# A change to a kernel

A Trainium2 kernel in raw Bass for eight cores. Each change is traced through the code before it is run; then its result is given, and at the end why.

## The inputs

From the reference program:

~~~python
D_MODEL = 1024
BATCH = 8
SEQ = 4096
DEPTH = 1
CHUNK = 64
Q_BLOCK = 128
MIX_WIDTH = D_MODEL
GLA_WIDTH = MIX_WIDTH // 2
DSA_WIDTH = MIX_WIDTH - GLA_WIDTH
GLA_HEADS = 4
GLA_DV = GLA_WIDTH // GLA_HEADS
GLA_DK = GLA_DV // 2
GLA_QK = GLA_HEADS * GLA_DK
GLA_LOWRANK = 16
GLA_TAU = 16.0
DSA_HEADS = 8
DSA_DH = DSA_WIDTH // DSA_HEADS
IDX_HEADS = 8
IDX_DIM = 64
TOPK_MAX = 256
D_FF = 2816
LN_EPS = 1e-5
RMS_EPS = 1e-6
DEEPNORM_ALPHA = (2.0 * DEPTH) ** 0.25
DEEPNORM_BETA = (8.0 * DEPTH) ** -0.25
IN_SPLITS = (GLA_QK, GLA_QK, GLA_WIDTH, GLA_WIDTH, GLA_LOWRANK,
             DSA_WIDTH, DSA_WIDTH, DSA_WIDTH, IDX_HEADS * IDX_DIM, IDX_DIM, IDX_HEADS)
IN_TOTAL = 2 * GLA_QK + 2 * GLA_WIDTH + GLA_LOWRANK + 3 * DSA_WIDTH + IDX_HEADS * IDX_DIM + IDX_DIM + IDX_HEADS
def setup_inputs(seed: int = 0) -> dict:
    key = jax.random.key(seed)
    ks = jax.random.split(key, 17)
    nrm = lambda k, shape, fan_in, gain=1.0: jax.random.normal(k, shape, jnp.float32) * (gain * fan_in ** -0.5)
    return {
        "x": jax.random.normal(ks[0], (BATCH, SEQ, D_MODEL), jnp.float32),
        "w_in": nrm(ks[1], (DEPTH, D_MODEL, IN_TOTAL), D_MODEL),
        "w_gla_a2": nrm(ks[2], (DEPTH, GLA_LOWRANK, GLA_QK), GLA_LOWRANK),
        "b_gla_a": 0.1 * jax.random.normal(ks[3], (DEPTH, GLA_QK), jnp.float32),
        "gla_norm_g": 1.0 + 0.02 * jax.random.normal(ks[4], (DEPTH, GLA_DV), jnp.float32),
        "w_out": nrm(ks[5], (DEPTH, MIX_WIDTH, D_MODEL), MIX_WIDTH, DEEPNORM_BETA),
        "ffn1_w_gu": nrm(ks[6], (DEPTH, D_MODEL, 2 * D_FF), D_MODEL),
        "ffn1_w_down": nrm(ks[7], (DEPTH, D_FF, D_MODEL), D_FF, DEEPNORM_BETA),
        "ffn2_w_gu": nrm(ks[8], (DEPTH, D_MODEL, 2 * D_FF), D_MODEL),
        "ffn2_w_down": nrm(ks[9], (DEPTH, D_FF, D_MODEL), D_FF, DEEPNORM_BETA),
        "ln1_g": 1.0 + 0.02 * jax.random.normal(ks[10], (DEPTH, D_MODEL), jnp.float32),
        "ln1_b": 0.02 * jax.random.normal(ks[11], (DEPTH, D_MODEL), jnp.float32),
        "ln2_g": 1.0 + 0.02 * jax.random.normal(ks[12], (DEPTH, D_MODEL), jnp.float32),
        "ln2_b": 0.02 * jax.random.normal(ks[13], (DEPTH, D_MODEL), jnp.float32),
        "ln3_g": 1.0 + 0.02 * jax.random.normal(ks[14], (DEPTH, D_MODEL), jnp.float32),
        "ln3_b": 0.02 * jax.random.normal(ks[15], (DEPTH, D_MODEL), jnp.float32),
    }
~~~

## The kernel

This version passes the check below. Parts that the changes do not touch are left out, as marked.

~~~python
from contextlib import ExitStack
import numpy as np
import concourse.bass as bass
import concourse.mybir as mybir
from concourse.alu_op_type import AluOpType as ALU
from concourse.bass_utils import run_bass_kernel_spmd
F32 = mybir.dt.float32
BF16 = mybir.dt.bfloat16
AF = mybir.ActivationFunctionType
AX = mybir.AxisListType
D = 1024
DFF = 2816
NFC = 22
SEQ = 4096
NCORES = 8
STK = 512
ALPHA = 2.0 ** 0.25
C_FFN = 0.25 / ALPHA
C_MIX = 1.0 / ALPHA
EPS_LN = 1e-5 / (ALPHA * ALPHA)
RMS_EPS = 1e-6
C_IDX = (64.0 ** -0.5) * (8.0 ** -0.5)
NEG = -30000.0
KIT = 12
TOPK = 256
RING = 3
NCV = 8
O_G1, O_D1, O_PJ, O_WO, O_G2, O_D2 = 0, 22, 34, 50, 54, 76
NCH = 88
MM_FFN = 22 * 16 + 2 * 88
MM_XT = 8
CF_ID = 0
CF_TRIN = 128
CF_CM = 256
CF_WA2 = 384
CF_BA = 640
CF_GN = 896
CF_P2 = 1024
CF_SEL = 1056
CF_GRP = 1184
CF_LNC = 1188
NCF = 1188 + 32
FILLS = [("ik", 7, 1, 0), ("iq0", 1, 1, 0), ("iq1", 2, 0, 1), ("iq2", 0, 1, 0), ("iq3", 7, 0, 1), ("iw", 1, 0, 1),
# ... lines 44 to 50 left out
FIX = {f[0]: n for n, f in enumerate(FILLS)}
CA = [sum(f[2] for f in FILLS[:n + 1]) for n in range(len(FILLS))]
CV = [sum(f[3] for f in FILLS[:n + 1]) for n in range(len(FILLS))]
TA, TV = CA[-1], CV[-1]
CHUNK_OF = {"ga": 0, "ik": 0, "iq": 1, "iw": 3, "dq": 4, "dk": 6, "gq": 8, "gk": 9, "gv": 10, "gg": 12, "dv": 14}
CHUNK_END = ["ik", "iq1", "iq3", "iw", "dq1", "dq3", "dk1", "dk3", "gq1", "gk1", None, "gv3", None, "gg3", None, "dv3"]
def build(T):
    NST = T // STK
    NQB = T // 128
    nc = bass.Bass("TRN2", target_bir_lowering=False, dynamic_dma_scratch_size=4096)
    x_d = nc.dram_tensor("x", [T, D], F32, kind="ExternalInput").ap()
    ws_d = nc.dram_tensor("ws", [NCH, 128, 2048], F32, kind="ExternalInput").ap()
    cf_d = nc.dram_tensor("cf", [128, NCF], F32, kind="ExternalInput").ap()
    lnp_d = nc.dram_tensor("lnp", [6, 128, D], F32, kind="ExternalInput").ap()
    out_d = nc.dram_tensor("out", [T, D], F32, kind="ExternalOutput").ap()
    wb_d = nc.dram_tensor("wb", [NCH, 128, 2048], BF16, kind="Internal").ap()
    hs_d = nc.dram_tensor("hs", [2, 4, 128, D], F32, kind="Internal").ap()
    es = ExitStack()
    def sb(name, shape, dt):
        return es.enter_context(nc.sbuf_tensor("sb_" + name, shape, dt))
    def sem(name):
        return es.enter_context(nc.semaphore(name))
# ... lines 73 to 77 left out
    xTs = [sb("xT0", [128, 8, STK], BF16), sb("xT1", [128, 8, STK], BF16)]
    aT = sb("aT", [128, NFC, STK], BF16)
    acc = sb("acc", [128, 4096], F32)
    qi = sb("qi", [128, 16, 4, 32], BF16)
    qT = sb("qT", [128, 4, STK], BF16)
    rhb = sb("rhb", [128, 8, 512], BF16)
    gub = sb("gub", [128, 2048], F32)
    gb = sb("gb", [128, 2, D], F32)
    omx = sb("omx", [128, 512], BF16)
    cf = sb("cf", [128, NCF], F32)
    identb = sb("identb", [128, 128], BF16)
    qgbd = sb("qgbd", [128, 2, 4, 256], BF16)
    kvm = sb("kvm", [128, 4096], BF16)
    atp = sb("atp", [128, 2048], BF16)
    gsil = sb("gsil", [128, 4, 512], BF16)
    Sst = sb("Sst", [128, 2, 128], F32)
    Sbt = sb("Sbt", [128, 4, 2, 128], BF16)
    wabs = sb("wabs", [128, 4, 2, 4], F32)
    wsgn = sb("wsgn", [128, 4, 2, 4], F32)
    Ssg = sb("Ssg", [128, 32, 32], BF16)
    small = sb("small", [128, 224], F32)
    kgT = kvm[:, 0:1024].rearrange("p (a t) -> p a t", a=2)
    ktok = kvm[:, 1024:2048].rearrange("p (t f) -> p t f", t=4)
    vg = kvm[:, 2048:4096].rearrange("p (t f) -> p t f", t=4)
    mb = kvm
    ATt = atp[:, :].rearrange("p (t f) -> p t f", t=4)
    PT = atp[:, :].rearrange("p (u f) -> p u f", u=2)
    junk = rhb[:, :, :].rearrange("p a t -> p (a t)")
    seg8 = junk[:, 0:512].bitcast(F32).rearrange("p (g e) -> p g e", g=32)
    th = [gub[:, 0:512], gub[:, 512:1024]]
    uc = [gub[:, 1024:1536], gub[:, 1536:2048]]
    xs = gub[:, :].bitcast(BF16).rearrange("p (t d) -> p t d", t=4)
    gaT = acc[:, 0:512]
    E1 = acc[:, 0:1024].rearrange("p (a t) -> p a t", a=2)
    E2 = acc[:, 1024:2048].rearrange("p (a t) -> p a t", a=2)
    spt = acc[:, 2048:3072].rearrange("p (a f) -> p a f", a=4)
    wgrp = acc[:, 3072:3200].rearrange("p (t h g) -> p t h g", t=4, h=8)
    identf = cf[:, CF_ID:CF_ID + 128]
    trin = cf[:, CF_TRIN:CF_TRIN + 128]
    cmask = cf[:, CF_CM:CF_CM + 128]
    wa2p = cf[:, CF_WA2:CF_WA2 + 256]
    ba_b = cf[:, CF_BA:CF_BA + 256]
    gn = cf[:, CF_GN:CF_GN + 128]
    pow2 = cf[:, CF_P2:CF_P2 + KIT + 1]
    one = cf[:, CF_P2:CF_P2 + 1]
    selm = cf[:, CF_SEL:CF_SEL + 128]
    grpm = cf[:, CF_GRP:CF_GRP + 4]
    lncol = cf[:, CF_LNC:CF_LNC + 32].rearrange("p (k j c) -> p k j c", k=2, j=2)
    def sm(a, b):
        return small[:, a:b]
    lnst, lnmv = sm(0, 48), sm(48, 56).rearrange("p (t j) -> p t j", t=4)
    lnvr, lnrs, lnnm = sm(56, 60), sm(60, 64), sm(64, 68)
    mhalf = sm(68, 84)
    gss, grs = sm(84, 100), sm(100, 116)
    rden = sm(116, 124)
    dlast = sm(124, 140).rearrange("p (b a t) -> p b a t", b=2, a=2)
    tauc = sm(140, 141)
    psum = es.enter_context(nc.psum_tensor("ps", [128, 4096], F32))
    ps = [psum[:, i * 512:(i + 1) * 512] for i in range(8)]
    d_cf = sem("d_cf")
    d_cv = [sem("d_cv%d" % i) for i in range(NCV)]
    d_w = [sem("d_w%d" % i) for i in range(RING)]
    d_xs = sem("d_xs")
    d_ld = [sem("d_ld%d" % i) for i in range(4)]
    d_st = [sem("d_st%d" % i) for i in range(4)]
    d_gb = sem("d_gb")
    p_tr, p_g, p_u, p_dc, p_dn = sem("p_tr"), sem("p_g"), sem("p_u"), sem("p_dc"), sem("p_dn")
    p_pj, p_ph, p_ga, p_gate, p_dec = sem("p_pj"), sem("p_ph"), sem("p_ga"), sem("p_gate"), sem("p_dec")
    p_gA, p_gI, p_go, p_gt = sem("p_gA"), sem("p_gI"), sem("p_go"), sem("p_gt")
    p_sc, p_hs, p_mk, p_lg, p_pv, p_om, p_wo = (sem("p_sc"), sem("p_hs"), sem("p_mk"), sem("p_lg"), sem("p_pv"),
                                                 sem("p_om"), sem("p_wo"))
    a_self = sem("a_self")
    a_xT, a_th, a_uc, a_nrm = sem("a_xT"), sem("a_th"), sem("a_uc"), sem("a_nrm")
    a_pj, a_gg, a_gaT, a_dln, a_dE = sem("a_pj"), sem("a_gg"), sem("a_gaT"), sem("a_dln"), sem("a_dE")
    a_Sb, a_sq, a_gT = sem("a_Sb"), sem("a_sq"), sem("a_gT")
    a_rel, a_acc, a_exp, a_omT = sem("a_rel"), sem("a_acc"), sem("a_exp"), sem("a_omT")
    v_self = sem("v_self")
    v_id, v_xT, v_t, v_res, v_var, v_nmr = sem("v_id"), sem("v_xT"), sem("v_t"), sem("v_res"), sem("v_var"), sem("v_nmr")
    v_pj, v_dadd = sem("v_pj"), sem("v_dadd")
    v_AT, v_Ss, v_gss, v_og = sem("v_AT"), sem("v_Ss"), sem("v_gss"), sem("v_og")
    v_sg, v_rel, v_mask, v_om, v_wo = sem("v_sg"), sem("v_rel"), sem("v_mask"), sem("v_om"), sem("v_wo")
    l_init, l_ln, l_g, l_gs, l_aT, l_rs, l_gp = (sem("l_init"), sem("l_ln"), sem("l_g"), sem("l_gs"), sem("l_aT"),
                                                 sem("l_rs"), sem("l_gp"))
    block = es.enter_context(nc.Block())
    SLOTS = range(-1, NST + 1)
    def has_dsa(s):
        return 0 <= s < NST
    def ffns(s):
        return ([(s - 1, 1)] if s >= 1 else []) + ([(s + 1, 0)] if s + 1 < NST else [])
    FNO, LNO, TRO, LDO, STO, W = {}, {}, {}, {}, {}, []
    for s_ in SLOTS:
        if has_dsa(s_):
            W += [("p", s_, o, O_PJ + o) for o in range(16)]
        if s_ >= 1:
            W += [("w", s_ - 1, o, O_WO + o) for o in range(4)]
            LNO[s_ - 1, 1] = len(LNO)
            TRO["y", s_ - 1] = len(TRO)
            LDO["h", s_ - 1] = len(LDO)
        for s2, k_ in ffns(s_):
            if k_ == 0:
                TRO["x", s2] = len(TRO)
                LDO["x", s2] = len(LDO)
            W += [("f", len(FNO), o, (O_G2 if k_ else O_G1) + o) for o in range(34)]
            FNO[s2, k_] = len(FNO)
            LNO[s2, 2 * k_] = len(LNO)
            if k_ == 0:
# ... lines 184 to 187 left out
    FIRST = {}
    for w_ in W:
        FIRST.setdefault(w_[3], len(FIRST))
    CAST = sorted(FIRST, key=lambda c: FIRST[c])
    WPOS = {w_[:3]: j_ for j_, w_ in enumerate(W)}
    def rows(d, s):
        return d[s * STK:(s + 1) * STK, :].rearrange("(a p) d -> a p d", p=128)
    def n_rel(qb):
        return sum(4 * (q // 4 + 1) for q in range(qb))
    def n_kt(qb):
        return sum(q // 4 + 1 for q in range(qb))
    def n_kb(qb):
        return sum(q + 1 for q in range(qb))
# ... lines 201 to 205 left out
        def slack(t):
            n = (4 * s + t + 2) * 128
            v = 2.8 * (s + 1) + 14 * (n * 1.04e-3 + 0.8) + (12 if t < 0 else 2)
            p = 1.75 * (s + 1) + (0.9 * (4 * s + t + 1) if t >= 0 else 6)
            return max(0, (v - p) / 0.25)
# ... lines 211 to 247 left out
    def events(s):
        ev, at = [], 0
        for n, (s2, k) in enumerate(ffns(s)):
# ... lines 251 to 257 left out
            for dh in range(2):
                ev += [(at + 352 + 88 * (dh + 1), "ev", (s2, k), 4 * dh + t4) for t4 in range(4)]
            at += MM_FFN
            ev += [(at, "st", (s2, k), 0), (at + 24, "rs", (s2, k), 0), (at + 28, "nm", (s2, k), 0),
                   (at + 32, "nr", (s2, k), 0), (at + 40, "gb", (s2, k), 0)]
        return sorted(ev, key=lambda e: e[0])
    def due(s):
        us, ev = units(s), events(s)
        out, at, j = [], 0, 0
        for i, u in enumerate(us):
            at += u[3]
            here = []
            while j < len(ev) and (ev[j][0] <= at or i == len(us) - 1):
                here.append(ev[j][1:])
                j += 1
            out.append(here)
        return out
    def fill_wait(e, s, n):
        if FILLS[n][2]:
            e.wait_ge(a_pj, s * TA + CA[n])
        if FILLS[n][3]:
            e.wait_ge(v_pj, s * TV + CV[n])
    def fill_before(n):
        for m in range(n - 1, -1, -1):
            if FILLS[m][1] == FILLS[n][1]:
                return m
        return None
    def chunk_read(e, j):
        kind, n, o, _c = W[j]
        if kind == "f" and o < O_D1:
            e.wait_ge(p_u, n * NFC + o + 1)
        elif kind == "f":
            d = o - O_D1
# ... lines 291 to 302 left out
    def _(pe):
        half = (slice(0, 64), slice(64, 128))
        def weights(kind, n, o):
            j = WPOS[kind, n, o]
            pe.wait_ge(d_w[j % RING], 16 * (j // RING + 1))
            return ring[:, j % RING, :]
        def turned(kind, s):
            tr = TRO[kind, s]
            if kind == "x":
                pe.wait_ge(d_xs, 16 * (s + 1))
            else:
                pe.wait_ge(a_nrm, 4 * (LNO[s, 0 if kind == "h" else 1] + 1))
            for c in range(8):
                if c >= 4:
                    pe.wait_ge(v_xT if c % 2 else a_xT, 4 * tr + (c - 4) // 2 + 1)
                for t4 in range(4):
                    o = ps[c % 4][:, t4 * 128:(t4 + 1) * 128]
                    if kind == "x":
                        ins = pe.matmul(o, xs[:, t4, c * 128:(c + 1) * 128], identb[:], start=t4 == 0, stop=t4 == 3)
                    else:
                        ins = pe.transpose(o, res[:, t4, c * 128:(c + 1) * 128], identf)
                ins.then_inc(p_tr, 1)
                yield
        def ffn(s, k):
            n = FNO[s, k]
            xT = xTs[s % 2]
            tr = TRO["y" if k else "x", s]
            pe.wait_ge(a_xT, 4 * tr + 4)
            pe.wait_ge(v_xT, 4 * tr + 4)
            for fc in range(NFC):
                f = n * NFC + fc
                wv = weights("f", n, fc).rearrange("p (c f) -> p c f", c=8)
                bg, bu = (0, 2)[fc % 2], (1, 3)[fc % 2]
                if fc >= 2:
                    pe.wait_ge(v_t, f - 1)
                for c in range(8):
                    ins = pe.matmul(ps[bg], wv[:, c, 0:128], xT[:, c, :], start=c == 0, stop=c == 7)
                    if c == 7:
                        ins.then_inc(p_g, 1)
                    yield
                if fc >= 2:
                    pe.wait_ge(a_uc, f - 1)
                for c in range(8):
                    ins = pe.matmul(ps[bu], wv[:, c, 128:256], xT[:, c, :], start=c == 0, stop=c == 7)
                    if c == 7:
                        ins.then_inc(p_u, 1)
                    yield
            pe.wait_ge(v_t, (n + 1) * NFC)
            pe.wait_ge(a_uc, (n + 1) * NFC)
            for dh in range(2):
                for g in range(6):
                    wv = weights("f", n, O_D1 + 6 * dh + g).rearrange("p (i f) -> p i f", i=4)
                    for i in range(min(4, NFC - 4 * g)):
                        fc = 4 * g + i
                        if dh == 0:
                            pe.wait_ge(l_aT, n * NFC + fc + 1)
                        for t4 in range(4):
                            if dh == 1 and fc == 0:
                                pe.wait_ge(v_res, 8 * n + t4 + 1)
                            ins = pe.matmul(ps[t4], aT[:, fc, t4 * 128:(t4 + 1) * 128], wv[:, i, :],
                                            start=fc == 0, stop=fc == NFC - 1)
                            if fc == NFC - 1:
                                ins.then_inc(p_dn, 1)
                            elif i == 3 and t4 == 3:
                                ins.then_inc(p_dc, 1)
                            yield
        def stream(s):
            for s2, k in ffns(s):
                if k == 0:
                    if s2 >= 2:
                        pe.wait_ge(v_res, 8 * FNO[s2 - 2, 1] + 8)
                    yield from turned("x", s2)
                yield from ffn(s2, k)
        def projection(s):
            xT = xTs[s % 2]
            tr = TRO["h", s]
            pe.wait_ge(a_xT, 4 * tr + 4)
            pe.wait_ge(v_xT, 4 * tr + 4)
            if s:
                pe.wait_ge(v_om, 4 * s)
                pe.wait_ge(a_omT, 4 * s)
            wv = weights("p", s, 0).rearrange("p (c f) -> p c f", c=8)
            for c in range(8):
                ins = pe.matmul(ps[0], wv[:, c, 0:128], xT[:, c, :], start=c == 0, stop=c == 7)
            ins.then_inc(p_ga, 1)
            for n in range(len(FILLS)):
# ... lines 389 to 407 left out
                elif kind == "iw":
                    wv = weights("p", s, CHUNK_OF[kind]).rearrange("p (c f) -> p c f", c=8)
                    for t4 in range(4):
                        for c in range(8):
                            ins = pe.matmul(ps[bank][:, t4 * 8:t4 * 8 + 8], xT[:, c, t4 * 128:(t4 + 1) * 128],
                                            wv[:, c, 0:8], start=t4 == 0 and c == 0, stop=t4 == 3 and c == 7)
                elif kind in ("gv", "gg", "dv"):
                    if name[2] != "0":
                        continue
                    for i in range(2):
                        wv = weights("p", s, CHUNK_OF[kind] + i).rearrange("p (c f) -> p c f", c=8)
                        for t4 in range(4):
# ... lines 420 to 423 left out
                            for c in range(8):
                                ins = pe.matmul(ps[b4][:, i * 256:(i + 1) * 256], xT[:, c, t4 * 128:(t4 + 1) * 128],
                                                wv[:, c, :], start=i == 0 and c == 0, stop=i == 1 and c == 7)
                            if i == 1:
# ... lines 428 to 431 left out
                else:
                    p = int(name[2]) if len(name) > 2 else 1
                    wv = weights("p", s, CHUNK_OF[kind] + p // 2).rearrange("p (c f) -> p c f", c=8)
                    for c in range(8):
                        ins = pe.matmul(ps[bank], wv[:, c, p % 2 * 128:(p % 2 + 1) * 128], xT[:, c, :],
                                        start=c == 0, stop=c == 7)
                ins.then_inc(p_pj, 1)
# ... lines 439 to 454 left out
        def gla(s, kind, i):
            if kind == "gA":
                pe.wait_ge(a_acc, n_kt(4 * s + 1))
            for t4 in range(4) if kind != "gO" else (i,):
# ... lines 459 to 471 left out
                elif kind == "gO":
# ... lines 473 to 475 left out
                    else:
                        pe.wait_ge(l_init, 1)
                    for h in range(4):
                        hsl = slice(h * 128, (h + 1) * 128)
# ... lines 480 to 489 left out
        def select(s, t4, b):
            qb = 4 * s + t4
            N = (qb + 1) * 128
            nb = 2 * (s + 1)
            c0, k0 = n_rel(qb), n_kt(qb)
            def cols(b):
                return min(512, N - b // 2 * 512)
# ... lines 497 to 524 left out
        def add_mask(u, r, bank):
            return pe.matmul(ps[bank].rearrange("p (h q) -> p h q", h=4)[:, :, half[r]],
                             mb[half[r], u * 128:(u + 1) * 128],
                             identb[half[r], half[r]].unsqueeze(1).to_broadcast([64, 4, 64]),
                             start=False, stop=r != bank % 2)
        def pv(s, t4, u):
            qb = 4 * s + t4
            pe.wait_ge(a_exp, n_kb(qb) + u + 1)
            for h in range(8):
                c = h % 2 * 512 + h // 2 * 128
                ins = pe.matmul(ps[6 + h // 4][:, h % 4 * 65:(h % 4 + 1) * 65], PT[:, u % 2, c:c + 128],
                                Vc[:, u, h * 65:(h + 1) * 65], start=u == 0 and h % 4 == 0,
                                stop=u == qb and h % 4 == 3)
            ins.then_inc(p_pv, 1)
# ... lines 539 to 560 left out
        def om(s, t4):
            qb = 4 * s + t4
            pe.wait_ge(v_om, qb + 1)
            for i in range(4):
                ins = pe.matmul(ps[4][:, i * 128:(i + 1) * 128], omx[:, i * 128:(i + 1) * 128], identb[:],
                                start=i == 0, stop=i == 3)
            ins.then_inc(p_om, 1)
        def wout(s):
            xT = xTs[s % 2]
            pe.wait_ge(a_gT, 4 * s + 4)
            pe.wait_ge(a_omT, 4 * s + 4)
            pe.wait_ge(v_om, 4 * s + 4)
            if s == NST - 1 and s >= 1:
                pe.wait_ge(v_res, 8 * FNO[s - 1, 1] + 8)
            for j in range(4):
                wv = weights("w", s, j).rearrange("p (c f) -> p c f", c=8)
                for t4 in range(4):
# ... lines 578 to 580 left out
                    for c in range(8):
                        ins = pe.matmul(ps[n % 8][:, 0:256], xT[:, c, t4 * 128:(t4 + 1) * 128], wv[:, c, :],
                                        start=c == 0, stop=c == 7)
                    ins.then_inc(p_wo, 1)
            pe.wait_ge(v_wo, 16 * s + 16)
        pe.wait_ge(d_cf, 16)
        pe.wait_ge(v_id, 1)
        for s in SLOTS:
            if has_dsa(s):
# ... lines 590 to 614 left out
    def _(act):
        def turned(kind, s, c):
            tr = TRO[kind, s]
            act.wait_ge(p_tr, 8 * tr + c + 1)
            dst = xTs[s % 2][:, c, :]
            if kind == "x":
                act.activation(dst, ps[c % 4], AF.Copy).then_inc(a_xT, 1)
            else:
                k = 0 if kind == "h" else 1
                act.activation(dst, ps[c % 4], AF.Identity, scale=lncol[:, k, 0, c:c + 1],
                               bias=lncol[:, k, 1, c:c + 1]).then_inc(a_xT, 1)
        def normalise(s, k):
            ln = LNO[s, k]
            act.wait_ge(v_nmr, ln + 1)
            for t4 in range(4):
                r = res[:, t4, :]
                act.activation(r, r, AF.Identity, scale=lnrs[:, t4:t4 + 1],
                               bias=lnnm[:, t4:t4 + 1]).then_inc(a_nrm, 1)
        def event(s, kind, which, i):
            if kind == "th":
                f = FNO[which] * NFC + i
                act.wait_ge(p_g, f + 1)
                if i >= 2:
                    act.wait_ge(l_aT, f - 1)
                act.activation(th[i % 2], ps[(0, 2)[i % 2]], AF.Tanh, scale=0.5).then_inc(a_th, 1)
            elif kind == "uc":
                f = FNO[which] * NFC + i
                act.wait_ge(p_u, f + 1)
                if i >= 2:
                    act.wait_ge(l_aT, f - 1)
                act.activation(uc[i % 2], ps[(1, 3)[i % 2]], AF.Copy).then_inc(a_uc, 1)
            elif kind == "xT" and i % 2 == 0:
                turned("x", which[0], i)
            elif kind == "nr":
                normalise(which[0], 2 * which[1])
        def projection(s):
            tok0 = s * STK
            if s:
                act.wait_ge(v_mask, 4 * s)
            act.wait_ge(p_ga, s + 1)
            act.activation(gaT, ps[0], AF.Copy).then_inc(a_gaT, 1)
            for n in range(len(FILLS)):
                name, bank, na, _nv = FILLS[n]
                kind = name.rstrip("0123456789")
                pv = ps[bank]
                if kind == "gg":
                    t4 = int(name[2])
                    act.wait_ge(p_pj, s * len(FILLS) + n + 1)
                    if t4 >= 2:
                        act.wait_ge(l_gs, 4 * s + t4 - 1)
                    act.activation(th[t4 % 2], pv, AF.Tanh, scale=0.5).then_inc(a_gg, 1)
                if not na:
                    continue
# ... lines 668 to 680 left out
                else:
                    dst = Vc[:, s * 4 + int(name[2]), :].rearrange("p (h e) -> p h e", e=65)[:, :, 0:64]
                    pv = pv.rearrange("p (h e) -> p h e", e=64)
                act.activation(dst, pv, AF.Copy).then_inc(a_pj, 1)
                if name == "iq0":
                    act.wait_ge(v_dadd, s + 1)
# ... lines 687 to 696 left out
        def state(s, t4):
            gi = 4 * s + t4
            act.wait_ge(v_Ss, gi + 1)
            nxt = (t4 + 1) % 4
            if gi + 1 >= 4:
                act.wait_ge(p_go, gi + 1 - 3)
            act.activation(Sbt[:, nxt, 0, :], Sst[:, 0, :], AF.Identity, scale=dlast[:, s % 2, 0, t4:t4 + 1])
            act.activation(Sbt[:, nxt, 1, :], Sst[:, 1, :], AF.Identity,
                           scale=dlast[:, s % 2, 1, t4:t4 + 1]).then_inc(a_Sb, 1)
        def gla(s, kind, i):
# ... lines 707 to 718 left out
            elif kind == "gT":
                for t4 in range(4):
                    act.wait_ge(p_gt, 4 * s + t4 + 1)
                    act.activation(xTs[s % 2][:, 0:4, t4 * 128:(t4 + 1) * 128],
                                   ps[4 + t4].rearrange("p (a t) -> p a t", a=4), AF.Copy).then_inc(a_gT, 1)
        def select(s, t4, b):
            qb = 4 * s + t4
            N = (qb + 1) * 128
# ... lines 727 to 738 left out
            if b >= 1 and b % 2 == 0:
                kt = b // 2 - 1
                ncol = min(512, N - kt * 512)
                act.wait_ge(p_hs, c0 // 2 + b)
                act.activation(acc[:, kt * 512:kt * 512 + ncol], ps[7][:, 0:ncol], AF.Copy).then_inc(a_acc, 1)
        def attend(s, t4, u):
            u0 = n_kb(4 * s + t4)
            act.wait_ge(p_lg, u0 + u + 1)
            if u0 + u >= 2:
                act.wait_ge(p_pv, u0 + u - 1)
            act.activation(PT[:, u % 2, :], psum[:, 4 * 512:6 * 512], AF.Exp, scale=0.125).then_inc(a_exp, 1)
        def om(s, t4):
            act.wait_ge(p_om, 4 * s + t4 + 1)
            act.activation(xTs[s % 2][:, 4:8, t4 * 128:(t4 + 1) * 128], ps[4].rearrange("p (a t) -> p a t", a=4),
                           AF.Copy).then_inc(a_omT, 1)
        act.wait_ge(l_init, 1)
        act.wait_ge(d_cf, 16)
        for s in SLOTS:
# ... lines 757 to 762 left out
            for (kind, t, i, _n), evs in zip(units(s), due(s)):
# ... lines 764 to 769 left out
                elif kind[0] == "g":
                    gla(s, kind, i)
                for ev in evs:
                    event(s, *ev)
            if s + 1 < NST:
                for c in range(0, 8, 2):
                    turned("h", s + 1, c)
    @block.vector
    def _(dve):
        own = [0]
        def after_own():
            dve.wait_ge(v_self, own[0])
        def mine(ins):
            ins.then_inc(v_self, 1)
            own[0] += 1
        def turned(kind, s, c):
            tr = TRO[kind, s]
            dve.wait_ge(p_tr, 8 * tr + c + 1)
            dst = xTs[s % 2][:, c, :]
            if kind == "x":
                dve.tensor_copy(dst, ps[c % 4]).then_inc(v_xT, 1)
            else:
                k = 0 if kind == "h" else 1
                dve.tensor_scalar(dst, ps[c % 4], lncol[:, k, 0, c:c + 1], lncol[:, k, 1, c:c + 1], ALU.mult,
                                  ALU.add).then_inc(v_xT, 1)
        def statistics(s, k):
            ln = LNO[s, k]
            if ln:
                dve.wait_ge(a_nrm, 4 * ln)
            for t4 in range(4):
                mine(dve.bn_stats(lnst[:, 12 * t4:12 * t4 + 6], res[:, t4, 0:512]))
                mine(dve.bn_stats(lnst[:, 12 * t4 + 6:12 * t4 + 12], res[:, t4, 512:1024]))
            after_own()
            for t4 in range(4):
                mine(dve.bn_aggr(lnmv[:, t4, :], lnst[:, 12 * t4:12 * t4 + 12]))
            after_own()
            dve.tensor_scalar(lnvr, lnmv[:, :, 1], EPS_LN, None, ALU.add).then_inc(v_var, 1)
        def mean_term(s, k):
            ln = LNO[s, k]
            dve.wait_ge(l_rs, ln + 1)
            dve.scalar_tensor_tensor(lnnm, lnmv[:, :, 0], -1.0, lnrs, ALU.mult, ALU.mult).then_inc(v_nmr, 1)
        def event(s, kind, which, i):
            n = FNO[which]
            if kind == "th":
                f = n * NFC + i
                dve.wait_ge(a_th, f + 1)
                dve.scalar_tensor_tensor(th[i % 2], th[i % 2], 1.0, ps[(0, 2)[i % 2]], ALU.add,
                                         ALU.mult).then_inc(v_t, 1)
            elif kind == "ev":
                dh, t4 = i // 4, i % 4
                dve.wait_ge(p_dn, 8 * n + i + 1)
                if dh == 0:
                    if which[1] == 0:
                        dve.wait_ge(d_ld[t4], 16 * (LDO["x", which[0]] + 1))
                    else:
                        dve.wait_ge(l_ln, 4 * LNO[which[0], 1] + t4 + 1)
                r = res[:, t4, dh * 512:(dh + 1) * 512]
                dve.scalar_tensor_tensor(r, ps[t4], C_FFN, r, ALU.mult, ALU.add).then_inc(v_res, 1)
            elif kind == "st":
                dve.wait_ge(v_res, 8 * n + 8)
                statistics(which[0], 2 * which[1])
            elif kind == "nm":
                mean_term(which[0], 2 * which[1])
            elif kind == "xT" and i % 2 == 1:
                turned("x", which[0], i)
        def projection(s):
            dve.wait_ge(p_gate, s + 1)
            dve.tensor_tensor(spt, psum[:, 3 * 512:5 * 512].rearrange("p (a f) -> p a f", a=4),
                              ba_b.unsqueeze(1).to_broadcast([128, 4, 256]), ALU.add).then_inc(v_dadd, 1)
            for n in range(len(FILLS)):
# ... lines 840 to 845 left out
                if kind == "gq":
                    p = int(name[2])
                    dve.wait_ge(a_dE, s + 1)
                    for hh in range(2):
                        r = slice(hh * 64, (hh + 1) * 64)
                        ins = dve.scalar_tensor_tensor(qgbd[r, p, :, hh * 128:(hh + 1) * 128],
                                                       pv[r, :].rearrange("p (a t) -> p a t", a=4), 0.125,
                                                       E1[r, p, :].rearrange("p (a t) -> p a t", a=4),
                                                       ALU.mult, ALU.mult)
                elif kind == "gk":
                    p = int(name[2])
                    ins = dve.tensor_tensor(kgT[:, p, :], pv, E2[:, p, :], ALU.mult)
                elif kind == "kt":
                    ins = dve.tensor_copy(ktok[:, 2:4, :], pv.rearrange("p (t f) -> p t f", t=2))
                elif kind == "iq":
                    ins = dve.tensor_copy(qi[:, :, int(name[2]), :], pv.rearrange("p (g q) -> p g q", g=16))
                elif kind == "gg":
                    t4 = int(name[2])
                    dve.wait_ge(a_gg, 4 * s + t4 + 1)
                    ins = dve.scalar_tensor_tensor(th[t4 % 2], th[t4 % 2], 1.0, pv, ALU.add, ALU.mult)
                elif kind == "iw":
                    ins = dve.tensor_tensor(
                        wgrp, pv[:, 0:32].rearrange("p (t h) -> p t h", t=4).unsqueeze(3).to_broadcast([128, 4, 8, 4]),
                        grpm.unsqueeze(1).unsqueeze(1).to_broadcast([128, 4, 8, 4]), ALU.mult)
                else:
                    wt = pv[:, 0:128].rearrange("p (t h g) -> p t h g", t=4, h=8)
                    for p in range(4):
                        r = slice(32 * p, 32 * p + 32)
                        mine(dve.tensor_scalar(wsgn[r], wt[r, :, 2 * p:2 * p + 2, :], 0.0, 2.0, ALU.is_ge, ALU.mult))
                    after_own()
                    mine(dve.tensor_scalar(wsgn[:], wsgn[:], -1.0, None, ALU.add))
                    after_own()
                    for p in range(4):
                        r = slice(32 * p, 32 * p + 32)
                        ins = dve.scalar_tensor_tensor(wabs[r], wt[r, :, 2 * p:2 * p + 2, :], C_IDX, wsgn[r],
                                                       ALU.mult, ALU.mult)
                ins.then_inc(v_pj, 1)
                if kind == "wt":
                    dve.tensor_tensor(Ssg[:], wsgn[:].rearrange("p t r g -> p (t r g)").unsqueeze(2).to_broadcast(
                        [128, 32, 32]), selm[:, 0:32].unsqueeze(1).to_broadcast([128, 32, 32]),
                        ALU.mult).then_inc(v_sg, 1)
        def gla(s, kind, i):
            if kind == "gA":
                for t4 in range(4):
                    dve.wait_ge(p_gA, 4 * s + t4 + 1)
                    dve.tensor_tensor(ATt[:, t4, :].rearrange("p (h t) -> p h t", h=4),
                                      ps[4 + t4].rearrange("p (h t) -> p h t", h=4),
                                      cmask.unsqueeze(1).to_broadcast([128, 4, 128]), ALU.mult).then_inc(v_AT, 1)
            elif kind == "gI":
                for t4 in range(4):
# ... lines 896 to 911 left out
            elif kind == "gO" and i == 3:
                dve.wait_ge(a_sq, 4 * s + 4)
                dve.tensor_scalar(gss, gss, 4.0 / 128.0, 4.0 * RMS_EPS, ALU.mult, ALU.add).then_inc(v_gss, 1)
            elif kind == "gT":
                dve.wait_ge(l_gp, s + 1)
                dve.wait_ge(l_gs, 4 * s + 4)
                for t4 in range(4):
                    for h in range(4):
# ... lines 920 to 924 left out
        def relu(s, t4, b):
            qb = 4 * s + t4
            N = (qb + 1) * 128
# ... lines 928 to 931 left out
            for g in (1, 3):
# ... lines 933 to 936 left out
                dve.tensor_scalar(rhb[:, i % 8, 0:ncol], ps[4 + i % 3][:, 0:ncol], wabs[:, t4, r, g:g + 1], 0.0,
                                  ALU.mult, ALU.max).then_inc(v_rel, 1)
        def search(s, t4):
            qb = 4 * s + t4
            N = (qb + 1) * 128
            a = acc[:, 0:N]
            dve.wait_ge(a_acc, n_kt(qb + 1))
            mine(dve.memset(acc[0:64, N - 64:N], -1e30))
            after_own()
            tau = tauc
            if qb >= 2:
                mn, mx = sm(160, 161), sm(161, 162)
                cc, h0, cnt, pm = sm(162, 163), sm(163, 164), sm(164, 165), sm(165, 166)
                hk = sm(168, 168 + KIT + 1)
                tau = sm(166, 167)
                segv = a.rearrange("p (j g) -> p g j", g=32)
                for g in range(32):
                    mine(dve.max(seg8[:, g, :], segv[:, g, :]))
                    if g % 8 == 7:
                        yield N * 0.26e-3 + 0.8
                after_own()
                mine(dve.tensor_reduce(mn, seg8[:, :, 7], AX.X, ALU.min))
                mine(dve.tensor_reduce(mx, seg8[:, :, 7], AX.X, ALU.max))
                after_own()
                mine(dve.tensor_tensor(cc, mx, mn, ALU.add))
                mine(dve.tensor_tensor(h0, mx, mn, ALU.subtract))
                after_own()
                mine(dve.tensor_scalar(cc, cc, 0.5, None, ALU.mult))
                mine(dve.tensor_scalar(h0, h0, 0.5, None, ALU.mult))
                after_own()
                mine(dve.tensor_scalar(hk, pow2, h0, None, ALU.mult))
                after_own()
                yield 1.5
                for k in range(KIT):
                    mine(dve.tensor_scalar(junk[:, 0:N], a, cc, 0.0, ALU.is_ge, ALU.add, accum_out=cnt))
                    after_own()
                    mine(dve.tensor_scalar(pm, cnt, TOPK - 0.5, 0.5, ALU.is_ge, ALU.subtract))
                    after_own()
                    mine(dve.scalar_tensor_tensor(cc, pm, hk[:, k:k + 1], cc, ALU.mult, ALU.add))
                    after_own()
                    yield N * 1.04e-3 + 0.8
                mine(dve.tensor_tensor(tau, cc, hk[:, KIT:KIT + 1], ALU.subtract))
                after_own()
            else:
                dve.wait_ge(l_init, 1)
                yield 0.1
        def mask(s, t4):
            qb = 4 * s + t4
            N = (qb + 1) * 128
            if t4 == 0:
                dve.wait_ge(p_go, 4 * s + 4)
            if qb:
                dve.wait_ge(p_lg, n_kb(qb))
            dve.tensor_scalar(mb[:, 0:N], acc[:, 0:N], sm(166, 167) if qb >= 2 else tauc, NEG, ALU.is_lt,
                              ALU.mult).then_inc(v_mask, 1)
        def output(s, t4):
            qb = 4 * s + t4
            dve.wait_ge(p_pv, n_kb(qb + 1))
            if qb:
                dve.wait_ge(p_om, qb)
            pv = psum[:, 6 * 512:8 * 512].rearrange("p (b f) -> p b f", b=2)[:, :, 0:260].rearrange(
                "p b (h e) -> p b h e", e=65)
            rd = rden.rearrange("p (b h) -> p b h", b=2)
            mine(dve.reciprocal(rd.unsqueeze(3), pv[:, :, :, 64:65]))
            after_own()
            for b in range(2):
                ins = dve.tensor_tensor(omx[:, b * 256:(b + 1) * 256].rearrange("p (h e) -> p h e", e=64),
                                        pv[:, b, :, 0:64], rd[:, b, :].unsqueeze(2).to_broadcast([128, 4, 64]),
                                        ALU.mult)
            ins.then_inc(v_om, 1)
        def wout(s):
            for j in range(4):
                for t4 in range(4):
                    n = 4 * j + t4
                    r = res[:, t4, j * 256:(j + 1) * 256]
                    dve.wait_ge(p_wo, 16 * s + n + 1)
                    if j == 0:
                        dve.wait_ge(d_ld[t4], 16 * (LDO["h", s] + 1))
                    dve.scalar_tensor_tensor(r, ps[n % 8][:, 0:256], C_MIX, r, ALU.mult,
                                             ALU.add).then_inc(v_wo, 1)
        COST = {"th": 0.7, "ev": 0.7, "st": 7.5, "nm": 0.3, "xT": 0.35}
        def stretch(s, t, us, evs):
            steps = search(s, t + 1) if -1 <= t < 3 and has_dsa(s) else iter(())
            masked = not (-1 <= t < 3 and has_dsa(s))
            clock, mine_clock = 0.0, 0.0
            for (kind, tt, i, n), ev in zip(us, evs):
                clock += max(0.9 + 0.25 * n, 1.85) if kind == "att" else 0.25 * n
                if kind in ("tail", "om") and not masked:
                    while mine_clock < clock - 0.25 * n:
                        c = next(steps, None)
                        if c is None:
                            mask(s, t + 1)
                            masked = True
                            break
                        mine_clock += c
                else:
                    while mine_clock < clock:
                        c = next(steps, None)
                        if c is None:
                            mine_clock = clock
                            break
                        mine_clock += c
                if kind == "pv":
                    output(s, t)
                    mine_clock += 1.3
                for e in ev:
                    event(s, *e)
                    mine_clock = max(mine_clock, clock) + COST.get(e[0], 0.0)
            if not masked:
                for _ in steps:
                    pass
                mask(s, t + 1)
        dve.wait_ge(d_cf, 16)
        dve.wait_ge(l_init, 1)
        dve.tensor_copy(identb[:], identf).then_inc(v_id, 1)
        for s in SLOTS:
            if has_dsa(s):
# ... lines 1054 to 1079 left out
    def _(pool):
        issued = [0]
        def cast(upto):
            while issued[0] < min(upto, NCH):
                i = issued[0]
                if i >= NCV:
                    pool.wait_ge(d_cv[i % NCV], 16 * (i // NCV))
                pool.dma_start(out=wb_d[CAST[i]], in_=ws_d[CAST[i]],
                               max_dma_last_dim=4096).then_inc(d_cv[i % NCV], 16)
                issued[0] += 1
        def load_gb(ln):
            k = {v: key[1] for key, v in LNO.items()}.get(ln)
            if k is None:
                return
            if ln:
                pool.wait_ge(l_ln, 4 * ln)
            for j in range(2):
                pool.dma_start(out=gb[:, j, :], in_=lnp_d[2 * k + j]).then_inc(d_gb, 16)
        def gain_bias(s, k):
            ln = LNO[s, k]
            pool.wait_ge(d_gb, 32 * (ln + 1))
            for t4 in range(4):
                r = res[:, t4, :]
                pool.wait_ge(a_nrm, 4 * ln + t4 + 1)
                if k < 2:
                    pool.wait_ge(p_tr, 8 * TRO["y" if k else "h", s] + 8)
                pool.tensor_tensor(r, r, gb[:, 0, :], ALU.mult).then_inc(l_g, 1)
                pool.wait_ge(l_g, 4 * ln + t4 + 1)
                pool.tensor_tensor(r, r, gb[:, 1, :], ALU.add).then_inc(l_ln, 1)
                if k != 1:
                    pool.wait_ge(l_ln, 4 * ln + t4 + 1)
                    dst = rows(out_d, s)[t4] if k else hs_d[s % 2, t4]
                    pool.dma_start(out=dst, in_=r).then_inc(d_st[t4], 16)
            load_gb(ln + 1)
        def rsqrt(s, k):
            pool.wait_ge(v_var, LNO[s, k] + 1)
            pool.tensor_tensor(lnrs, lnvr, mhalf[:, 0:4], ALU.pow).then_inc(l_rs, 1)
        def stage_x(s):
            pool.dma_start(out=xs, in_=x_d[s * STK:(s + 1) * STK, :].rearrange("(a p) d -> p a d",
                                                                               p=128)).then_inc(d_xs, 16)
        def event(s, kind, which, i):
            if kind == "uc":
                f = FNO[which] * NFC + i
                pool.wait_ge(v_t, f + 1)
                pool.wait_ge(a_uc, f + 1)
                pool.tensor_tensor(aT[:, i, :], th[i % 2], uc[i % 2], ALU.mult).then_inc(l_aT, 1)
                if s < 0:
                    cast(NCV + 1 + i if i < NFC - 1 else 38)
                elif s == 0:
                    cast(54 + 2 * (i + 1))
            elif kind == "xs":
                pool.wait_ge(l_aT, (FNO[which[0] - 2, 1] + 1) * NFC)
                stage_x(which[0])
            elif kind == "rs":
                rsqrt(which[0], 2 * which[1])
            elif kind == "gb" and which[1] == 1:
                gain_bias(which[0], 2)
        stage_x(0)
        cast(NCV)
        pool.memset(Vc[:], 1.0)
        pool.memset(Sst[:], 0.0)
        pool.memset(Sbt[:], 0.0)
        pool.memset(dlast, 1.0)
        pool.memset(mhalf, -0.5)
        pool.memset(tauc, -1e29)
        pool.memset(qgbd[:], 0.0).then_inc(l_init, 1)
        load_gb(0)
        for s in SLOTS:
            if has_dsa(s):
                for t4 in range(4):
                    pool.wait_ge(v_pj, s * TV + CV[FIX["gg%d" % t4]])
                    pool.tensor_tensor(gsil[:, t4, :].rearrange("p (h v) -> p h v", h=4),
                                       th[t4 % 2].rearrange("p (h v) -> p h v", h=4),
                                       gn.unsqueeze(1).to_broadcast([128, 4, 128]), ALU.mult).then_inc(l_gs, 1)
                if s == 0 and NST > 1:
                    pool.wait_ge(l_gs, 4)
                    stage_x(1)
            if s >= 1:
                rsqrt(s - 1, 1)
                gain_bias(s - 1, 1)
            for (kind, t, i, _n), evs in zip(units(s), due(s)):
                if kind == "gO" and i == 3:
                    pool.wait_ge(v_gss, s + 1)
                    pool.tensor_tensor(grs, gss, mhalf, ALU.pow).then_inc(l_gp, 1)
                for ev in evs:
                    event(s, *ev)
            if s + 1 < NST:
                gain_bias(s + 1, 0)
# ... lines 1168 to 1172 left out
    def _(sp):
        def load_rows(kind, s, stored):
            for t4 in range(4):
                if stored is not None:
                    sp.wait_ge(d_st[t4], 16 * (STO[stored] + 1))
                src = rows(x_d, s)[t4] if kind == "x" else hs_d[s % 2, t4]
                sp.dma_start(out=res[:, t4, :], in_=src).then_inc(d_ld[t4], 16)
        sp.dma_start(out=cf[:], in_=cf_d).then_inc(d_cf, 16)
        load_rows("x", 0, None)
        for j, (kind, n, o, c) in enumerate(W):
# ... lines 1183 to 1187 left out
            for s in range(1, NST):
                if (kind, n, o) == ("f", FNO[s, 0], 12):
                    load_rows("x", s, ("h", 0) if s == 1 else ("o", s - 2))
            if kind == "p" and n >= 1 and o == 8:
# ... lines 1192 to 1196 left out
def _chunk_cols(w, cols_list):
    out = np.zeros((128, 8, 256), np.float32)
    o = 0
    for cols in cols_list:
        sel = w[:, cols]
        n = sel.shape[1]
        out[:, :, o:o + n] = sel.reshape(8, 128, n).transpose(1, 0, 2)
        o += n
    return out.reshape(128, 2048)
def _build_ws(w_in, w_out, w_gu1, w_d1, w_gu2, w_d2):
    chunks = []
    def ffn_chunks(w_gu, w_d):
        for fc in range(NFC):
            chunks.append(_chunk_cols(w_gu, [np.arange(fc * 128, (fc + 1) * 128),
                                             np.arange(DFF + fc * 128, DFF + (fc + 1) * 128)]))
        for dh in range(2):
            for g in range(6):
                a = np.zeros((128, 4, 512), np.float32)
                for i in range(4):
                    fc = 4 * g + i
                    if fc < NFC:
                        a[:, i, :] = w_d[fc * 128:(fc + 1) * 128, dh * 512:(dh + 1) * 512]
                chunks.append(a.reshape(128, 2048))
# ... lines 1220 to 1254 left out
_NC_CACHE = {}
# ... lines 1256 to 1273 left out
def kernel(**inputs):
    res = _run(inputs, SEQ)
    out = np.stack([np.asarray(r["out"], np.float32) for r in res.results], 0)
    return out
~~~

## The check

Each version is built for the chip and then run in the instruction-level simulator with its race detector on. The run must end, and the outputs must be finite and agree with the reference within bounds. A version can fail by a data race, a semaphore race, a deadlock, NaN or inf, wrong values, a read of memory that it has not written, or a refusal by the build. The simulator fills memory that was never written with NaN and refuses most reads of bytes that still belong to an earlier tile.

## Change 1, to the kernel above

~~~diff
--- before.py
+++ after.py
@@ -105,7 +105,6 @@
     junk = rhb[:, :, :].rearrange("p a t -> p (a t)")
     seg8 = junk[:, 0:512].bitcast(F32).rearrange("p (g e) -> p g e", g=32)
     th = [gub[:, 0:512], gub[:, 512:1024]]
-    uc = [gub[:, 1024:1536], gub[:, 1536:2048]]
     xs = gub[:, :].bitcast(BF16).rearrange("p (t d) -> p t d", t=4)
     gaT = acc[:, 0:512]
     E1 = acc[:, 0:1024].rearrange("p (a t) -> p a t", a=2)
@@ -147,17 +146,18 @@
     p_sc, p_hs, p_mk, p_lg, p_pv, p_om, p_wo = (sem("p_sc"), sem("p_hs"), sem("p_mk"), sem("p_lg"), sem("p_pv"),
                                                  sem("p_om"), sem("p_wo"))
     a_self = sem("a_self")
-    a_xT, a_th, a_uc, a_nrm = sem("a_xT"), sem("a_th"), sem("a_uc"), sem("a_nrm")
+    a_xT, a_th, a_nrm = sem("a_xT"), sem("a_th"), sem("a_nrm")
     a_pj, a_gg, a_gaT, a_dln, a_dE = sem("a_pj"), sem("a_gg"), sem("a_gaT"), sem("a_dln"), sem("a_dE")
     a_Sb, a_sq, a_gT = sem("a_Sb"), sem("a_sq"), sem("a_gT")
     a_rel, a_acc, a_exp, a_omT = sem("a_rel"), sem("a_acc"), sem("a_exp"), sem("a_omT")
     v_self = sem("v_self")
-    v_id, v_xT, v_t, v_res, v_var, v_nmr = sem("v_id"), sem("v_xT"), sem("v_t"), sem("v_res"), sem("v_var"), sem("v_nmr")
+    v_id, v_xT, v_t, v_aT, v_res, v_var, v_nmr = (sem("v_id"), sem("v_xT"), sem("v_t"), sem("v_aT"), sem("v_res"),
+                                                  sem("v_var"), sem("v_nmr"))
     v_pj, v_dadd = sem("v_pj"), sem("v_dadd")
     v_AT, v_Ss, v_gss, v_og = sem("v_AT"), sem("v_Ss"), sem("v_gss"), sem("v_og")
     v_sg, v_rel, v_mask, v_om, v_wo = sem("v_sg"), sem("v_rel"), sem("v_mask"), sem("v_om"), sem("v_wo")
-    l_init, l_ln, l_g, l_gs, l_aT, l_rs, l_gp = (sem("l_init"), sem("l_ln"), sem("l_g"), sem("l_gs"), sem("l_aT"),
-                                                 sem("l_rs"), sem("l_gp"))
+    l_init, l_ln, l_g, l_gs, l_rs, l_gp = (sem("l_init"), sem("l_ln"), sem("l_g"), sem("l_gs"), sem("l_rs"),
+                                           sem("l_gp"))
     block = es.enter_context(nc.Block())
     SLOTS = range(-1, NST + 1)
     def has_dsa(s):
@@ -341,21 +341,20 @@
                         ins.then_inc(p_g, 1)
                     yield
                 if fc >= 2:
-                    pe.wait_ge(a_uc, f - 1)
+                    pe.wait_ge(v_aT, f - 1)
                 for c in range(8):
                     ins = pe.matmul(ps[bu], wv[:, c, 128:256], xT[:, c, :], start=c == 0, stop=c == 7)
                     if c == 7:
                         ins.then_inc(p_u, 1)
                     yield
             pe.wait_ge(v_t, (n + 1) * NFC)
-            pe.wait_ge(a_uc, (n + 1) * NFC)
             for dh in range(2):
                 for g in range(6):
                     wv = weights("f", n, O_D1 + 6 * dh + g).rearrange("p (i f) -> p i f", i=4)
                     for i in range(min(4, NFC - 4 * g)):
                         fc = 4 * g + i
                         if dh == 0:
-                            pe.wait_ge(l_aT, n * NFC + fc + 1)
+                            pe.wait_ge(v_aT, n * NFC + fc + 1)
                         for t4 in range(4):
                             if dh == 1 and fc == 0:
                                 pe.wait_ge(v_res, 8 * n + t4 + 1)
@@ -635,14 +634,8 @@
                 f = FNO[which] * NFC + i
                 act.wait_ge(p_g, f + 1)
                 if i >= 2:
-                    act.wait_ge(l_aT, f - 1)
+                    act.wait_ge(v_aT, f - 1)
                 act.activation(th[i % 2], ps[(0, 2)[i % 2]], AF.Tanh, scale=0.5).then_inc(a_th, 1)
-            elif kind == "uc":
-                f = FNO[which] * NFC + i
-                act.wait_ge(p_u, f + 1)
-                if i >= 2:
-                    act.wait_ge(l_aT, f - 1)
-                act.activation(uc[i % 2], ps[(1, 3)[i % 2]], AF.Copy).then_inc(a_uc, 1)
             elif kind == "xT" and i % 2 == 0:
                 turned("x", which[0], i)
             elif kind == "nr":
@@ -815,6 +808,11 @@
                 dve.wait_ge(a_th, f + 1)
                 dve.scalar_tensor_tensor(th[i % 2], th[i % 2], 1.0, ps[(0, 2)[i % 2]], ALU.add,
                                          ALU.mult).then_inc(v_t, 1)
+            elif kind == "uc":
+                f = n * NFC + i
+                dve.wait_ge(v_t, f + 1)
+                dve.wait_ge(p_u, f + 1)
+                dve.tensor_tensor(aT[:, i, :], th[i % 2], ps[(1, 3)[i % 2]], ALU.mult).then_inc(v_aT, 1)
             elif kind == "ev":
                 dh, t4 = i // 4, i % 4
                 dve.wait_ge(p_dn, 8 * n + i + 1)
@@ -1014,7 +1012,7 @@
                         dve.wait_ge(d_ld[t4], 16 * (LDO["h", s] + 1))
                     dve.scalar_tensor_tensor(r, ps[n % 8][:, 0:256], C_MIX, r, ALU.mult,
                                              ALU.add).then_inc(v_wo, 1)
-        COST = {"th": 0.7, "ev": 0.7, "st": 7.5, "nm": 0.3, "xT": 0.35}
+        COST = {"th": 0.7, "uc": 0.7, "ev": 0.7, "st": 7.5, "nm": 0.3, "xT": 0.35}
         def stretch(s, t, us, evs):
             steps = search(s, t + 1) if -1 <= t < 3 and has_dsa(s) else iter(())
             masked = not (-1 <= t < 3 and has_dsa(s))
@@ -1120,15 +1118,14 @@
         def event(s, kind, which, i):
             if kind == "uc":
                 f = FNO[which] * NFC + i
-                pool.wait_ge(v_t, f + 1)
-                pool.wait_ge(a_uc, f + 1)
-                pool.tensor_tensor(aT[:, i, :], th[i % 2], uc[i % 2], ALU.mult).then_inc(l_aT, 1)
+                if s <= 0:
+                    pool.wait_ge(v_aT, f + 1)
                 if s < 0:
                     cast(NCV + 1 + i if i < NFC - 1 else 38)
                 elif s == 0:
                     cast(54 + 2 * (i + 1))
             elif kind == "xs":
-                pool.wait_ge(l_aT, (FNO[which[0] - 2, 1] + 1) * NFC)
+                pool.wait_ge(v_aT, (FNO[which[0] - 2, 1] + 1) * NFC)
                 stage_x(which[0])
             elif kind == "rs":
                 rsqrt(which[0], 2 * which[1])
~~~

### Trace

**Step 1. The diff, hunk by hunk.**
- The views: `uc` (`gub[:, 1024:2048]`) goes; `th` and `xs` stay on `gub`.
- Semaphores: `a_uc` and `l_aT` go; `v_aT` is new.
- PE `ffn`, up half: the wait on `a_uc` at `f - 1` becomes one on `v_aT` at `f - 1` (banks 1 and 3).
- PE `ffn`, before the down half: `pe.wait_ge(a_uc, (n + 1) * NFC)` is removed. The per-`fc` wait changes from `l_aT` to `v_aT` (banks 0 to 3, `aT`).
- ACT `event`: "th" waits on `v_aT`; the "uc" copy out of PSUM is removed.
- DVE `event`: a new "uc" branch multiplies `th` by bank 1 or 3 into `aT`.
- `COST` gains "uc", which changes only how the search steps are interleaved.
- Pool `event`: the multiply is removed, a `v_aT` wait is kept for `s <= 0`, and "xs" waits on `v_aT`.

**Step 2. Is the new DVE instruction legal, and are its inputs written?** `dve.tensor_tensor(aT[:, i, :], th[i % 2], ps[(1, 3)[i % 2]], ALU.mult)` has [128, 512] shapes throughout. One input is SBUF, one is PSUM, and the output is bf16 in SBUF. The Trainium skill's PSUM page allows a VectorE instruction one tensor input from PSUM, so this form is allowed. `th` is the result of the preceding DVE `scalar_tensor_tensor`, and `dve.wait_ge(v_t, f + 1)` waits for its completion, as a same-engine read after write needs. The bank is filled by PE, and `dve.wait_ge(p_u, f + 1)` covers the eighth matmul. Operands and inputs close on these two waits.

**Step 3. Gate and up loop, first trips.** With n = 0:
- fc = 0 writes ps[0] and ps[1].
- fc = 1 writes ps[2] and ps[3].
- fc = 2 waits `v_t >= 1` before gate bank 0, then `v_aT >= 1` before up bank 1.

The reader of bank 1 for f = 0 is now DVE "uc" 0, whose completion raises `v_aT` to 1. At fc = 12, `v_aT >= 11` covers f = 10, the last user of bank 1. At fc = 21, `v_aT >= 20` covers f = 19 on bank 3. Reuse inside the loop closes on `pe.wait_ge(v_aT, f - 1)`.

**Step 4. Reuse of `th`.** ACT writes `th[i % 2]` for i = 2 after `v_aT >= 1`, so DVE "uc" 0 has read `th[0]`. At i = 21 it waits for 20, which covers f = 19. For i = 0 and 1 of a later FFN there is no direct wait. However, `p_g` for that FFN comes from PE after the earlier FFN's down half, which waited for `v_aT >= n * NFC + 22` at its fc = 21. This closes on the per-`fc` wait together with ACT's `p_g` wait.

**Step 5. What did the removed PE wait order?** Down-projection accumulators are `ps[t4]` for t4 = 0 to 3, so they take both gate banks (0, 2) and both up banks (1, 3). The old code waited `v_t >= 22` for the gate readers and `a_uc >= 22` for the up readers. The new code keeps only the first of these in front of the loop. Can the wait inside the loop replace the second?

With n = 0, dh = 0, g = 0, i = 0, so fc = 0, the line `pe.wait_ge(v_aT, n * NFC + fc + 1)` asks for `v_aT >= 1`. That was met at the first "uc" event. PE then issues t4 = 0, 1, 2, 3 with `start=True` into ps[0], ps[1], ps[2] and ps[3], with no other wait between them.

**Step 6. Who still reads those banks then?** The last up chunk is fc = 21, and 21 % 2 = 1 places it in ps[3]. Its reader is DVE "uc" 21, which waits `v_t >= 22` and `p_u >= 22`, then reads ps[3] and raises `v_aT` to 22. The PE conditions met before the ps[3] write are `v_t >= 22`, `v_aT >= 1` and the weight wait. `v_t = 22` is the completion of "th" 21, which precedes "uc" 21 on DVE by the latter's own wait. It therefore says nothing about "uc" 21 having read its bank.

**Step 7. Could the weight wait supply the order?** `weights("f", n, O_D1)` waits on `d_w` for chunk o = 22. With RING = 3, that slot was last held by o = 19, and `chunk_read` for `o < O_D1` waits on `p_u` at `n * NFC + 20`. This is a PE count, and it comes before "uc" 21. The sp lines around the ring load are left out in part; the printed `chunk_read` names only `p_u` for such a chunk. No order arises there.

**Step 8. Is the overlap real in time?** `p_g` 22 is raised eight matmuls before `p_u` 22. ACT's tanh and DVE's "th" 21 can run under the eight up matmuls, so `v_t` can be 22 when PE leaves the up loop. `p_u` 22 then releases "uc" 21 on DVE while PE goes on with four 512-column matmuls, the fourth into ps[3]. At the skill's isolated warm gap of about 216 ns, that write starts roughly 0.65 µs after `p_u`. A DVE instruction of 512 columns at one element per cycle takes over 0.5 µs, so the two touch bank 3 together or in the wrong order. The `v_aT >= 22` wait at fc = 21 comes eighty-four matmuls later. The Trainium skill's PSUM page states that a TensorE write against a VectorE access in one bank and quadrant is not arbitrated, and asks for a semaphore by bank.

**Step 9. Bank 1 as well.** "uc" 20 reads ps[1]. The event times on the left-out lines decide whether it precedes "th" 21 on DVE. If it does, in-order DVE completion may shelter it. The finding on bank 3 does not depend on that.

**Step 10. Remaining places.** `aT[:, i, :]` of the next FFN is written after that FFN's `p_u`, which PE raises after the previous down matmuls, so it closes there. `stage_x(s)` over `gub` waits for all 22 `v_aT` of the FFN before it; for `stage_x(1)`, Pool's own waits at s = -1 go up to 22. Casting keeps its pace by the `s <= 0` wait. `v_aT` is incremented by DVE alone, so no wait can be met by another engine's increment. No cycle appears: DVE's "uc" needs PE's `p_u`, raised before PE waits for `v_aT` of that f.

**Step 11. Weighing.** One fault stands: in every FFN, already at slot -1, the first down matmul into ps[3] is unordered with DVE's read of up chunk 21. It exists on every schedule as a missing order, and the race detector meets it before values are compared. If undetected, the last up chunk would also be spoiled, giving wrong values. The forecast is a data race on PSUM bank 3.

Verdict before the run: it fails with a data race (chance of passing: 4 in 100).

### Result

The version failed with a data race.

~~~text
PsumBankConflict: PSUM bank conflict (core 0): PE WRITE(ps) and the earlier DVE READ(ps) both use PSUM bank 3, partitions 0-31, and nothing orders them: the earlier instruction is DVE instruction #49 and engine PE is only synchronized with DVE instructions through #48.
Prior Instruction I-39088 : DVE TensorTensor out=[dt.bfloat16@sb_aT_set+10752:[[11264, 128], [1, 512]]] in=[dt.float32@sb_gub_set+512:[[2048, 128], [1, 512]], dt.float32@ps_set+1536:[[4096, 128], [1, 512]]] op=AluOpType.mult  update:S[v_aT]++1
Current Instruction I-507 :  PE Matmult out=[dt.float32@ps_set+1536:[[4096, 128], [1, 512]]] in=[dt.bfloat16@sb_ring_set+2048:[[6144, 128], [1, 512]], dt.bfloat16@sb_aT_set+384:[[11264, 128], [1, 128]]] start_tensor_calc=True stop_tensor_calc=False tile_size=(128, 128) tile_position=(0, 0) 
~~~

## Trying a fix

Steps 5 and 6 found it. The prior `aT` offset 10752 is 21 * 512, hence "uc" 21; the PE write reads `aT` at 384, hence fc 0, t4 3, bank 3. PE needs all 22 counts of `v_aT` before the down half, which also covers bank 1.

~~~diff
--- before.py
+++ after.py
@@ -349,4 +349,5 @@
                     yield
             pe.wait_ge(v_t, (n + 1) * NFC)
+            pe.wait_ge(v_aT, (n + 1) * NFC)
             for dh in range(2):
                 for g in range(6):
~~~

Count (n + 1) * NFC is reached only when DVE has finished "uc" 21, so both up banks are read before the first down write. That event needs only `p_u` and `v_t` of work PE has already issued. The new risk is a deadlock, if the left-out event schedule places "uc" 21 behind a DVE wait for later PE work; the removed `a_uc` wait stood at the same point for the same event, which makes that unlikely. Chance of passing: 86 in 100.

The patched version passed the check.

The run confirms that the full `v_aT` wait closes the reported race, and that the deadlock the forecast named, which rests on the left-out event schedule, does not occur in the checked run; the patched version was not run on a chip. The patch cures the fault. It gives up only the overlap of the first three down matmuls with "uc" 21. The `v_t` wait kept above it is now redundant, since each "uc" first waits for `v_t`.

## Why change 1 failed

The rule comes from the PSUM page of the Trainium skill: the hardware does not arbitrate a TensorE write against a VectorE read in one bank and quadrant, so the bank's next writer has to wait for its last reader. In the passing kernel `pe.wait_ge(a_uc, (n + 1) * NFC)` did that for the up banks. The code of the failing version leaves the order open, so a chip can return wrong data and error 1004. No chip run is shown.

The trace in hindsight. The forecast was right. Steps 5 and 6 decided it.

Step 8 goes too far in "so the two touch bank 3 together or in the wrong order": its own figures put the write at 3 × 216 = 648 ns and 512 columns at 533 ns, so overlap is possible but not shown. Step 11 repeats this in "would also be spoiled"; the code shows only that it could be. Step 8's "eighty-four" counts from the start of the down loop; from the racing write it is 80.

Step 9 left bank 1 open. PE wrote bank 1 earlier without a report and was synchronized through #48, so "uc" 20 was sheltered there. Step 6 leaves out of its list PE's up-loop wait at fc = 21, `v_aT >= 20`, which does not reach "uc" 21 either. Step 7 rested partly on left-out lines, but the message confirms that no order came from them.

To carry over. When a PSUM reader moves to another engine and its semaphore goes, check every wait on the old semaphore, including the one before the bank's next user. A per-chunk wait that starts at the first count does not replace a wait for the last reader.
